# A change to a kernel

A Trainium2 kernel in raw Bass. Each change is traced through the code before it is run; then its result is given, and at the end why.

## The inputs

From the reference program:

~~~python
D_MODEL = 1024
BATCH = 1
SEQ = 1024
DEPTH = 2
DEC_BATCH = 8
DEC_SEQ = 8
PAST_LEN = 8192
PAGE_SIZE = 128
N_EVEN = (DEPTH + 1) // 2
N_ODD = DEPTH // 2
HG_HEADS = 4
HG_KDIM = 128
HG_VDIM = D_MODEL // 2 // HG_HEADS
HG_QDIM = HG_HEADS * HG_KDIM
HG_WIDTH = HG_HEADS * HG_VDIM
MLA_HEADS = 4
QK_NOPE = 128
QK_ROPE = 64
V_HEAD = 128
Q_LORA = 384
KV_LORA = 256
LAT_DIM = KV_LORA + QK_ROPE
MLA_WIDTH = MLA_HEADS * V_HEAD
MLA_SCALE = (QK_NOPE + QK_ROPE) ** -0.5
ROPE_THETA = 10000.0
Q_BLOCK = 128
NEG_BIG = -1e30
TINY = 1e-30
GLA_HEADS = 4
GLA_KEY = D_MODEL // 2
GLA_VAL = D_MODEL
GLA_HK = GLA_KEY // GLA_HEADS
GLA_HV = GLA_VAL // GLA_HEADS
GATE_RANK = 16
GATE_TAU = 16.0
D_FF = 4 * D_MODEL
CHUNK = 64
EPS = 1e-6
EVEN_SPLIT = [HG_QDIM, HG_QDIM, HG_WIDTH, HG_WIDTH, Q_LORA, KV_LORA, QK_ROPE]
EVEN_COLS = sum(EVEN_SPLIT)
ODD_SPLIT = [GLA_KEY, GLA_KEY, GLA_VAL, GLA_VAL, GATE_RANK]
ODD_COLS = sum(ODD_SPLIT)
kernel_name = 'hybrid_hgrn2_mla_gla_decode_step'
~~~

The reference program's inputs, by name, type and shape:

~~~text
x_prompt: float32 [1, 1024, 1024]
x_sample: float32 [8, 8, 1024]
cache_mla: float32 [1, 640, 128, 320]
state_hgrn: float32 [1, 8, 4, 128, 128]
state_gla: float32 [1, 8, 4, 128, 256]
page_table: int32 [8, 64]
norm_mix: float32 [2, 1024]
norm_mlp: float32 [2, 1024]
norm_final: float32 [1024]
w_in_even: float32 [1, 1024, 2752]
lower_bounds: float32 [1, 512]
hgrn_norm: float32 [1, 128]
q_norm: float32 [1, 384]
w_uq: float32 [1, 384, 768]
kv_norm: float32 [1, 256]
w_uk: float32 [1, 4, 256, 128]
w_uv: float32 [1, 4, 256, 128]
w_out_even: float32 [1, 1024, 1024]
w_in_odd: float32 [1, 1024, 3088]
w_alpha2: float32 [1, 16, 512]
b_alpha: float32 [1, 512]
gla_norm: float32 [1, 256]
w_out_odd: float32 [1, 1024, 1024]
w_up: float32 [2, 1024, 4096]
w_down: float32 [2, 4096, 1024]
~~~

## The kernel

This version passes the check below. Parts that the changes do not touch are left out, as marked.

~~~python
import math
from contextlib import ExitStack
import numpy as np
import concourse.bass as bass
from concourse import mybir
F32 = mybir.dt.float32
F32R = mybir.dt.float32r
I32 = mybir.dt.int32
ACT = mybir.ActivationFunctionType
ALU = mybir.AluOpType
AX = mybir.AxisListType
P = 128
D = 1024
KD = D // P
SEQ = 1024
NB, TS = 8, 8
NS = NB * TS
T = SEQ + NS
HEADS = 4
# ... lines 20 to 33 left out
LEVELS = [1, 2, 4, 8, 16, 32, 64]
# ... lines 35 to 60 left out
    def sem(self, name):
        self.sems.append(self.nc.alloc_semaphore(f"{self.name}_{name}"))
        return self.sems[-1]
# ... lines 64 to 67 left out
    def block(self):
        return self.stack.enter_context(self.nc.Block())
# ... lines 70 to 101 stand in the diff
    return pe.matmul(out, w_lo, x_hi, start=False, stop=last, skip_group_check=onto)
def keep_running(pe, K, bank, count):
# ... lines 104 to 108 left out
def load_stage(nc, K, following, second):
    with Stage(nc, "load", K.used) as s:
# ... lines 111 to 117 left out
        def _(sp):
            load_following(sp, K, following, K.first_in)
            fetch(sp, 1)
            sp.dma_start(K.acc[:, 0:KD * P].rearrange("p (k n) -> p k n", n=P), second).then_inc(K.second_in, 16)
# ... lines 122 to 134 left out
def store_stage(nc, K):
    with Stage(nc, "store", K.used) as s:
# ... lines 137 to 141 left out
        turned, squared, rooted, inverted, normed = (s.sem(n) for n in ("turned", "squared", "rooted", "inverted", "normed"))
# ... lines 143 to 149 left out
        def _(pe):
            for tile in range(TILES):
                if tile >= 4:
                    pe.wait_ge(normed, tile - 3)
# ... lines 154 to 169 left out
        def _(dve):
            dve.wait_ge(weight_in, 16)
            for tile in range(TILES):
# ... lines 173 to 178 left out
                dve.scalar_tensor_tensor(out=y[0:n, tile % 4, :], in0=tp[tile % 4][0:n], scalar=rstd[0:n, tile:tile + 1],
                                         in1=weight[0:n, :], op0=ALU.mult, op1=ALU.mult).then_inc(normed, 1)
        @block.sync
        def _(sp):
            sp.dma_start(weight[:], K.norm_final.rearrange("(a d) -> a d", a=1).broadcast_to([P, D])).then_inc(weight_in, 16)
            for tile in range(TILES):
                sp.wait_ge(normed, tile + 1)
# ... lines 186 to 246 left out
class FirstWeights:
# ... lines 248 to 250 left out
    def half(self, i):
        return [v[:, i * 512:(i + 1) * 512] for v in self.views]
# ... lines 253 to 281 left out
    for step in range(KD + LAG):
# ... lines 283 to 301 left out
def mlp_stage(nc, K, name, norm, w_up, w_down, following):
    PAIRS, HALF = FF // (2 * P), T // 2
    C = HALF // 2
    N = len(PRODUCTS)
    at = {p: n for n, p in enumerate(PRODUCTS)}
# ... lines 307 to 317 left out
    STEPS = STEPS_UP + len(DOWN)
# ... lines 319 to 325 left out
    with Stage(nc, name, K.used) as s:
# ... lines 327 to 335 left out
        X = [s.ps(f"X{i}", [P, 2, 512]) for i in range(2)]
        Y, Z = s.ps("Y", [P, 2, 512]), s.ps("Z", [P, 2, 512])
# ... lines 338 to 424 left out
        FIRST_FORMS = {1: (0, 0), 2: (1, 0), 3: (1, 1), B12: (0, 1)}
# ... lines 426 to 493 left out
        def _(act):
# ... lines 495 to 518 left out
            def x_high(p):
                n = place[p]
                for kt in range(4):
                    if p in FIRST_FORMS:
                        odd, half = FIRST_FORMS[p]
# ... lines 524 to 686 left out
        def _(dve):
# ... lines 688 to 691 left out
            def x_low(p):
                n = place[p]
                for kt in range(4):
                    dve.wait_ge(xhi_done, 4 * HIGHS.index(p) + kt + 1)
                    if p in FIRST_FORMS:
                        odd, half = FIRST_FORMS[p]
# ... lines 698 to 703 left out
            def plain_out(m, n):
                part = PARTS[n]
                bank, b, half = {"11": (X[0], b11, 0), "21": (Y, b21, 0), "12": (Z, b12, 1), "22": (X[1], b22, 1)}[part]
# ... lines 707 to 723 left out
            def c_relu(m, p):
                b, half, n = {2: (b11, 0, 0), 7: (b22, 1, 1), 3: (b12, 1, 2)}[p]
# ... lines 726 to 756 left out
            def down_add(v, p):
                i = step_down[v, p]
                g = v % GROUPS
                bank, k, half = {1: (X[v % 2], 0, 0), 2: (Y, 0, 0), 6: (X[v % 2], 0, 1), 5: (Z, 1, 1), 7: (X[v % 2], 1, 1),
# ... lines 761 to 944 left out
def even_stage(nc, K, M):
# ... lines 946 to 949 left out
    at = {name: g for g, name in enumerate(GROUPS)}
# ... lines 951 to 956 left out
    with Stage(nc, "even", K.used) as s:
# ... lines 958 to 960 left out
        bank = [[s.ps(f"bank{i}{c}", [P, 512]) for c in range(NC)] for i in range(2)]
# ... lines 962 to 978 left out
        first = FirstWeights(s, K.first, *(v[:, 0].rearrange("p k n -> p (k n)") for v in (w_hi, w_lo)), hi_done, lo_done)
        s.take_over([K.const_in, K.first_in, K.second_in, *K.x_in])
        second = K.acc[:, 0:KD * P].rearrange("p (k n) -> p k n", n=P)
# ... lines 982 to 1168 left out
def latent_stage(nc, K, M):
# ... lines 1170 to 1183 left out
    at = {name: n for n, (name, _) in enumerate(USES)}
# ... lines 1185 to 1189 left out
    with Stage(nc, "latent", K.used) as s:
# ... lines 1191 to 1207 left out
        def wait_filled(eng, name):
            eng.wait_ge(filled, at[name] + 1)
        def wait_read(eng, name):
            eng.wait_ge(read_dve if USES[at[name]][1] == "D" else read_act, read_at[name])
        def pairs(ap):
# ... lines 1213 to 1230 left out
        def _(pe):
# ... lines 1232 to 1241 left out
            def queries(g):
# ... lines 1243 to 1406 left out
    if step in M.TWICE:
# ... lines 1408 to 1423 left out
        S = [s.ps(f"S{i}", [P, SEQ]) for i in range(2)]
# ... lines 1425 to 1431 left out
        M.levels = K.first[:].bitcast(I32).rearrange("p (l t) -> p l t", l=len(LEVELS) + 1)
# ... lines 1433 to 1598 left out
def even_mix_stage(nc, K, M, following):
    Q = HEADS * TS
    GR, BL = 4, 4
    STEPS = NB * PAGES // (GR * BL)
# ... lines 1603 to 1608 left out
        return 5 if step in M.TWICE else 8
# ... lines 1610 to 1615 left out
    C = SEQ // P
    L, LS, UC = len(LEVELS) + 1, 4, 4
    SLOTS = 2 * STEPS // HEADS
    LEAD = 4
# ... lines 1620 to 1639 left out
        for step in range(STEPS):
# ... lines 1641 to 1648 left out
    at = {name: n for n, (name, _) in enumerate(USES)}
# ... lines 1650 to 1655 left out
    def sigmoids_at(step):
        return any(2 * step + LEAD - SLOTS * h == 14 for h in range(HEADS))
    with Stage(nc, "mix", K.used) as s:
        lat = s.sb("lat", [P, RING - M.AHEAD, ROWF])
        keys = s.sb("keys", [P, 3 * 5 * 256])
# ... lines 1661 to 1668 left out
        hq, logf, hk, hb, soft, q_dec = (K.xT[:, i, :] for i in (M.HQ, M.LOGF, M.HK, M.HB, 4, 5))
        x = [K.xT[:, 6, :], K.xT[:, 7, :]]
        gate_sig, ho = x
        dec = s.sb("dec", [P, 2, T])
        sq, rstd = dec[:, 0, :], dec[:, 1, :]
# ... lines 1674 to 1679 stand in the diff
        levels, starts, own = M.levels, K.acc, s.sb("own", [NS, NB])
        M.kd_more, M.kd_more_in = s.sb("kd_more", [P, 4, LAT]), s.sem("kd_more_in")
        last_dec = s.sb("last_dec", [P, C + NB])
# ... lines 1683 to 1688 stand in the diff
        mask_in, table_in = s.sem("mask_in"), s.sem("table_in")
        kd_in = M.kd_in
# ... lines 1691 to 1705 left out
            "q_silu", "q_ready", "logged", "clamped", "b_made", "k_diff", "expb_out", "k_decay"))
        q_dec_made, k_dec_made, diffed, decayed, x_made, paired, a_out = (s.sem(n) for n in (
# ... lines 1708 to 1714 stand in the diff
            return slice(base + h * P, base + (h + 1) * P)
        def half(ap, m, second):
            n = ap.shape[-1]
            return ap.rearrange("p (n m) -> p n m", m=2 * m)[:, :, m:2 * m] if second else \
                ap.rearrange("p (n m) -> p n m", m=2 * m)[:, :, 0:m]
        def width(n):
            return T if n + 1 < LS else SEQ
# ... lines 1722 to 1743 left out
        def _(sp):
# ... lines 1745 to 1750 left out
            def store_o(h):
                sp.wait_ge(final, h + 1)
# ... lines 1753 to 1763 left out
            def output_gate(h):
                if h:
                    sp.wait_ge(final, h)
                sp.dma_start(gate[:], K.z[row(Z_G, h), :]).then_inc(gate_in, 16)
            def next_query(h):
                sp.wait_ge(x_made, 7 * h + 7)
                sp.wait_ge(paired, L * h + 1)
# ... lines 1771 to 1808 left out
            sp.wait_ge(a_out, L * HEADS)
            load_following(sp, K, following, following_in)
            sp.wait_ge(x_made, 7 * HEADS)
            sp.wait_ge(paired, L * HEADS)
# ... lines 1813 to 1827 left out
        def _(pool):
# ... lines 1829 to 1840 left out
            def difference(h, n):
# ... lines 1842 to 1845 left out
                if n == 1 and h:
                    pool.wait_ge(normed, h)
                if n >= 2:
                    pool.wait_ge(x_made, 7 * h + n - 1)
                w, d = width(n), LEVELS[n]
                blocks = hb[:, 0:w].rearrange("p (n m) -> p n m", m=2 * d)
                pool.tensor_tensor(dec[:, n % 2, 0:w].rearrange("p (n m) -> p n m", m=2 * d), blocks,
                                   blocks[:, :, d - 1:d].broadcast_to([P, w // (2 * d), 2 * d]),
                                   ALU.subtract).then_inc(diffed, 1)
            def own_values(h):
                pool.wait_ge(*emptied(("v", h, 2)))
                if h:
# ... lines 1858 to 1863 stand in the diff
            def slot(n):
                for h in range(HEADS):
                    own_slot = n + LEAD - SLOTS * h
# ... lines 1867 to 1869 left out
                        difference(h, own_slot - 4)
# ... lines 1871 to 1876 stand in the diff
                pool.wait_ge(M.o_stored[i], 16 * HEADS // 2)
# ... lines 1878 to 1880 left out
            for n in range(-2 - LEAD, 0):
# ... lines 1882 to 1889 left out
        def _(pe):
# ... lines 1891 to 1906 left out
            def score(step):
# ... lines 1908 to 1915 left out
                def part(odd, c, j, rows):
# ... lines 1917 to 1927 left out
                    return pe.matmul(out, q[rows, f, b, :], keys[rows, col:col + 256], start=first, stop=last)
                for j in range(GR):
                    part(0, 2, j, slice(0, ROPE))
                for j in range(GR):
                    part(1, 2 if j in turned_groups(M, step) else 0, j, slice(ROPE, P))
# ... lines 1933 to 1945 left out
            def value(step):
# ... lines 1947 to 1951 left out
                for h in range(HEADS):
                    if 2 * (step + 1) == SLOTS * h + 16 - LEAD:
# ... lines 1954 to 1959 stand in the diff
                        end = pe.matmul(O[j * Q:(j + 1) * Q, 0:KV_LORA], pT[:, place[r], j * Q:(j + 1) * Q],
# ... lines 1961 to 1970 left out
            def level(h, li):
                if li == 0:
# ... lines 1973 to 1975 left out
                        pe.wait_ge(h_o_out, h)
# ... lines 1977 to 1991 stand in the diff
                b = bank(("U", h, n))
# ... lines 1993 to 1996 left out
                                    start=True, stop=True)
# ... lines 1998 to 2003 stand in the diff
                    end = pe.matmul(HB[:, c, :], v_tok[:, c, :], a[:, c, :], start=True, stop=(c == 0))
                    if c:
                        end = pe.matmul(HB[:, c, :], state[:, c - 1, :], q_dec[:, c * P:(c + 1) * P], start=False, stop=True)
                end.then_inc(h_valued, 1)
                pe.wait_ge(s0_in, 16 * h + 16)
                pe.wait_ge(gathered, (SLOTS * h + 14 - LEAD) // 2)
                pe.matmul(o_sample, v_tok[0:NS, C, :], a[0:NS, C, 0:NS], start=True, stop=False)
                for bi in range(NB):
                    t = slice(bi * TS, (bi + 1) * TS)
                    end = pe.matmul(o_sample[:, t], s0[:, bi, :], q_dec[:, SEQ + bi * TS:SEQ + (bi + 1) * TS], start=False,
                                    stop=(bi == NB - 1))
                end.then_inc(h_valued, 1)
# ... lines 2016 to 2058 left out
            for step in range(STEPS):
                later = step + 1 < STEPS
# ... lines 2061 to 2076 left out
        def _(act):
            def copy_keys(step, u):
# ... lines 2079 to 2082 left out
                act.activation(keys[:, u * 512:u * 512 + w], bank_of(("k", step, u))[:, 0:w], ACT.Copy).then_inc(read_act, 1)
# ... lines 2084 to 2100 left out
            def sigmoids(h):
                if h:
                    act.wait_ge(f_in, 16 * h)
                if h:
                    act.wait_ge(x_made, 7 * h)
                    act.wait_ge(k_dec_made, h)
                    act.wait_ge(paired, L * (h - 1) + 1)
# ... lines 2108 to 2114 left out
            def gate_sigmoid(h):
                act.wait_ge(gate_in, 16 * h + 16)
                act.wait_ge(paired, L * h + L)
# ... lines 2118 to 2121 left out
            def decay_forms(h):
                if h:
                    act.wait_ge(b_made, h)
                    act.wait_ge(h_valued, 2 * h)
# ... lines 2126 to 2129 left out
            def decays(h, n):
# ... lines 2131 to 2133 left out
                act.activation(half(d, LEVELS[n], True), half(d, LEVELS[n], True), ACT.Exp).then_inc(decayed, 1)
# ... lines 2135 to 2143 left out
            def copy_values(h):
                if h:
                    act.wait_ge(h_valued, 2 * h)
# ... lines 2147 to 2165 left out
            def root(h):
                act.wait_ge(*emptied(("m", h, NC - 1)))
                act.activation(rstd, rstd, ACT.Exp, scale=-0.5).then_inc(rstd_out, 1)
# ... lines 2169 to 2217 left out
            for step in range(STEPS):
                later = step + 1 < STEPS
# ... lines 2220 to 2225 left out
                early = 4 if sigmoids_at(step) else 2
# ... lines 2227 to 2236 left out
        def _(dve):
            def copy_keys(step, u):
# ... lines 2239 to 2242 left out
                dve.tensor_copy(keys[:, u * 512:u * 512 + w], bank_of(("k", step, u))[:, 0:w]).then_inc(read_dve, 1)
# ... lines 2244 to 2281 left out
            def to_chunk_end(h):
# ... lines 2283 to 2285 left out
                for t0, t1, w in ((0, SEQ, P), (SEQ, T, TS)):
                    bl = hb[:, t0:t1].rearrange("p (n m) -> p n m", m=w)
                    end = dve.tensor_tensor(soft[:, t0:t1].rearrange("p (n m) -> p n m", m=w),
                                            bl[:, :, w - 1:w].broadcast_to([P, (t1 - t0) // w, w]), bl, ALU.subtract)
                end.then_inc(k_diff, 1)
            def decayed_queries(h):
# ... lines 2292 to 2295 left out
                dve.tensor_copy(last_dec[:, C:C + NB], q_dec[:, SEQ + TS - 1:T:TS]).then_inc(last_made, 1)
                dve.wait_ge(last_made, h + 1)
# ... lines 2298 to 2303 left out
            def scale(h, n):
                d, w, z = LEVELS[n], width(n), n % 2
                dve.wait_ge(decayed, 7 * h + n + 1)
                if n == 0 and h:
                    dve.wait_ge(gate_made, h)
                if n == 1 and h:
                    dve.wait_ge(ho_stored, 16 * h)
                if n >= 2:
                    dve.wait_ge(paired, L * h + n)
                dve.tensor_tensor(half(x[z][:, 0:w], d, False), half(dec[:, z, 0:w], d, False),
                                  half(hk[:, 0:w], d, False), ALU.mult)
                dve.tensor_tensor(half(x[z][:, 0:w], d, True), half(dec[:, z, 0:w], d, True),
                                  half(hq[:, 0:w], d, True), ALU.mult).then_inc(x_made, 1)
            def keep(h, li):
                dve.wait_ge(paired, L * h + li + 1)
# ... lines 2319 to 2335 stand in the diff
                if li == 0:
                    dve.copy_predicated(a[0:NS, C, 0:NS], levels[0:NS, 0, 0:NS], pair[0]).then_inc(a_out, 1)
                    return
                d = LEVELS[li - 1]
                dve.copy_predicated(half(a[0:NS, C, 0:NS], d, True), half(levels[0:NS, li, 0:NS], d, True),
                                    half(pair[li % 2], d, True)).then_inc(a_out, 1)
            def states(h, n):
                dve.wait_ge(*filled(("U", h, n)))
                b = bank_of(("U", h, n))
                if n == 0 and h:
                    dve.wait_ge(state_stored, 16 * h)
                    dve.wait_ge(h_valued, 2 * h)
# ... lines 2348 to 2356 left out
            def sample_states(h):
                dve.wait_ge(h_valued, 2 * h + 2)
# ... lines 2359 to 2367 left out
            def normalise(h):
                dve.wait_ge(rstd_out, h + 1)
                dve.wait_ge(h_o_out, h + 1)
                dve.scalar_tensor_tensor(out=ho, in0=ho, scalar=w_norm[:, 0:1], in1=rstd, op0=ALU.mult, op1=ALU.mult
                                         ).then_inc(normed, 1)
            def apply_gate(h):
                dve.wait_ge(gate_made, h + 1)
                dve.wait_ge(normed, h + 1)
                dve.tensor_tensor(ho, ho, gate[:], ALU.mult).then_inc(final, 1)
# ... lines 2377 to 2449 left out
            for step in range(STEPS):
                later = step + 1 < STEPS
# ... lines 2452 to 2466 left out
def odd_stage(nc, K, G, following):
# ... lines 2468 to 2473 left out
    at = {name: g for g, name in enumerate(GROUPS)}
# ... lines 2475 to 2480 left out
    LS = 4
# ... lines 2482 to 2500 left out
    with Stage(nc, "odd", K.used) as s:
# ... lines 2502 to 2504 left out
        bank = [[s.ps(f"bank{i}{c}", [P, 512]) for c in range(NC)] for i in range(2)]
# ... lines 2506 to 2524 left out
        diffed, decayed, form_made, last_made, scan_in = (s.sem(n) for n in (
# ... lines 2526 to 2528 left out
        first = FirstWeights(s, K.first, *(v[:, 0].rearrange("p k n -> p (k n)") for v in (w_hi, w_lo)), hi_done, lo_done)
        block = s.block()
        wv = K.w_in_odd[0].rearrange("(k p) n -> p k n", p=P)
        def half(ap, m, second):
            return ap.rearrange("p (n m) -> p n m", m=2 * m)[:, :, m:2 * m] if second else \
                ap.rearrange("p (n m) -> p n m", m=2 * m)[:, :, 0:m]
# ... lines 2535 to 2652 left out
        def _(dve):
# ... lines 2654 to 2694 left out
            def scale(h, n):
# ... lines 2696 to 2711 left out
                dve.tensor_tensor(half(d, m, True), half(d, m, True), half(q[:, 0:w], m, True), ALU.mult).then_inc(form_made, 1)
# ... lines 2713 to 2720 left out
        def _(pool):
            s.clear_used()
            def split(g):
                i = g % 2
                if g == GATE:
                    pool.wait_ge(raw_in[i], 16 * (g // 2 + i))
                    pool.tensor_tensor(w_gate[:, :, 0:GATE_RANK], raw[i][:, :, 0:GATE_RANK],
                                       K.norms[:, 2, :].unsqueeze(2).broadcast_to([P, KD, GATE_RANK]), ALU.mult).then_inc(lo_done, 1)
# ... lines 2729 to 2802 left out
def gla_stage(nc, K, G):
    VC = 2
    V = VC * P
    C = SEQ // P
    L, LS = len(LEVELS) + 1, 4
# ... lines 2808 to 2810 left out
    UC = 512 // V
    SLOTS = L
# ... lines 2813 to 2824 left out
    def banks_in_order():
        uses = []
        for p in range(HEADS + 1):
            for i in range(SLOTS):
# ... lines 2829 to 2832 left out
                if p and i == sample_slot(p):
                    uses.append((("os", p - 1, 0), "A"))
# ... lines 2835 to 2845 left out
    at = {name: n for n, (name, _) in enumerate(USES)}
# ... lines 2847 to 2851 left out
    with Stage(nc, "gla", K.used) as s:
        f = G.f
        v, early_gate = s.sb("v", [P, VC, T]), s.sb("gate", [P, VC, T])
        k_dec, q_dec = s.sb("k_dec", [P, T]), s.sb("q_dec", [P, T + QW - TS])
        o_turned = s.sb("o_turned", [P, 2, V])
# ... lines 2857 to 2867 stand in the diff
        norm_in, cleared, own4_made = s.sem("norm_in"), s.sem("cleared"), s.sem("own4_made")
        k_in, v_in, q_in, gate_in, s0_in = (s.sem(n) for n in ("k_in", "v_in", "q_in", "gate_in", "s0_in"))
# ... lines 2870 to 2876 stand in the diff
        block = s.block()
        def half(ap, m, second):
            return ap.rearrange("p (n m) -> p n m", m=2 * m)[:, :, m:2 * m] if second else \
                ap.rearrange("p (n m) -> p n m", m=2 * m)[:, :, 0:m]
# ... lines 2881 to 2888 left out
        def wait_filled(eng, name):
            eng.wait_ge(filled, at[name] + 1)
# ... lines 2891 to 2898 left out
        def rows(base, h, width=P):
            return slice(base + h * width, base + (h + 1) * width)
        @block.sync
        def _(sp):
            def load_item(h, i):
                n = ITEMS * h + i
                before_h, before = divmod(n - FB, ITEMS)
                sp.wait_ge(paired, L * before_h + max(before - 1, 0) + 1)
# ... lines 2907 to 2919 left out
            def load_queries(h):
                if h:
                    sp.wait_ge(filled, at["os", h - 1, 0] + 1)
                sp.dma_start(q_dec[:, 0:T], K.forms[h, Q_DEC, :, :]).then_inc(q_in, 16)
            def load_gate(h):
                if h + 1 == HEADS:
                    sp.wait_ge(paired, L * HEADS)
                elif h:
                    sp.wait_ge(final, VC * h)
# ... lines 2929 to 2959 left out
        def _(pool):
# ... lines 2961 to 2967 left out
            def own_values(h):
# ... lines 2969 to 2972 left out
                else:
                    for sem, value in zip(G.z_out, G.z_stored):
# ... lines 2975 to 2980 stand in the diff
                sq = sq_of(h)
# ... lines 2982 to 2988 left out
            for p in range(HEADS + 1):
# ... lines 2990 to 2995 stand in the diff
                        store_s0(p - 1)
# ... lines 2997 to 3003 left out
        def _(pe):
# ... lines 3005 to 3008 left out
            def level(h, li):
                if li == 0:
                    wait_item(pe, h, 0)
                    wait_item(pe, h, 1)
                    first, second = item(h, 0), item(h, 1)
# ... lines 3014 to 3023 stand in the diff
                pe.wait_ge(k_in, 16 * h + 16)
# ... lines 3025 to 3050 left out
            def values(h, part):
# ... lines 3052 to 3057 stand in the diff
                    out, of = b[:, n * P:(n + 1) * P], slice(vc * P, (vc + 1) * P)
# ... lines 3059 to 3074 left out
            def sample_values(h):
                b = bank(("os", h, 0))
                pe.wait_ge(a_out, L * h + L)
                wait_read(pe, ("oq", h, 0))
                own_rows = K.ident[:].rearrange("p (j n) -> p j n", n=QW)[:, :, 0:TS]
                for vc in range(VC):
                    out, of = b[:, vc * NS:(vc + 1) * NS], slice(vc * P, (vc + 1) * P)
# ... lines 3082 to 3120 left out
        def _(act):
            def value_out(h, part):
# ... lines 3123 to 3127 left out
                if part == 0 and 2 <= h < HEADS - 1:
                    act.wait_ge(final, VC * (h - 1))
                act.activation(o_of(h)[:, vc, t], b[:], ACT.Copy).then_inc(o_read, 1)
                act.activation(sq_of(h)[:, vc, t], b[:], ACT.Square).then_inc(read_act, 1)
            def sample_out(h):
                b = bank_of(("os", h, 0))[:, 0:VC * NS].rearrange("p (c t) -> p c t", c=VC)
                wait_filled(act, ("os", h, 0))
                if h == HEADS - 1:
                    act.wait_ge(paired, L * HEADS)
                act.activation(o_of(h)[:, :, SEQ:T], b, ACT.Copy)
                act.activation(sq_of(h)[:, :, SEQ:T], b, ACT.Square).then_inc(read_act, 1)
                wait_read(act, ("os", h, 0))
# ... lines 3140 to 3151 left out
            def copy_values(h):
                if h:
                    wait_filled(act, ("os", h - 1, 0))
# ... lines 3155 to 3163 left out
            def gate_silu(h):
                act.wait_ge(*((last_gate_in, 16) if h + 1 == HEADS else (gate_in, 16 * h + 16)))
                act.activation(gate_of(h)[:], gate_of(h)[:], ACT.Silu).then_inc(gate_made, 1)
            def roots(h):
                if h:
                    act.wait_ge(normed, VC * h)
# ... lines 3170 to 3174 left out
                act.activation(rstd[:], rstd[:], ACT.Exp, scale=-0.5).then_inc(rstd_out, 1)
            def queries_out(h):
                wait_filled(act, ("oq", h, 0))
                if h:
                    wait_filled(act, ("os", h - 1, 0))
                act.activation(o_turned[:].rearrange("p m v -> p (m v)"), bank_of(("oq", h, 0))[:], ACT.Copy).then_inc(read_act, 1)
            for p in range(HEADS + 1):
                for i in range(SLOTS):
# ... lines 3183 to 3194 left out
                    if 0 < p < HEADS and i == 7:
                        roots(p - 1)
        @block.vector
        def _(dve):
            def keep(h, li):
                dve.wait_ge(paired, L * h + li + 1)
                a_h = a[:, h % 2, :, :]
                if li == 0:
                    if h >= 2:
# ... lines 3204 to 3215 stand in the diff
                end.then_inc(a_out, 1)
            def states(h, groups):
# ... lines 3218 to 3234 left out
            def sample_states(h):
                wait_filled(dve, ("os", h, 0))
# ... lines 3237 to 3247 left out
            def normalise(h):
                dve.wait_ge(rstd_out, h + 1)
                dve.wait_ge(o_read, 5 * h + 5)
                dve.wait_ge(norm_in, 16)
                for c in range(VC):
                    dve.scalar_tensor_tensor(out=o_of(h)[:, c, :], in0=o_of(h)[:, c, :], scalar=w_norm[:, c:c + 1],
                                             in1=rstd[:], op0=ALU.mult, op1=ALU.mult).then_inc(normed, 1)
            def apply_gate(h):
                dve.wait_ge(gate_made, h + 1)
                for c in range(VC):
                    dve.wait_ge(normed, VC * h + c + 1)
                    dve.tensor_tensor(K.xT[:, VC * h + c, :], o_of(h)[:, c, :], gate_of(h)[:, c, :], ALU.mult).then_inc(final, 1)
# ... lines 3260 to 3277 left out
def even_out_stage(nc, K, M, following):
# ... lines 3279 to 3284 left out
    with Stage(nc, "evenout", K.used) as s:
# ... lines 3286 to 3294 left out
        bank = [[s.ps(f"bank{i}{c}", [P, 512]) for c in range(NC)] for i in range(2)]
# ... lines 3296 to 3304 left out
        first = FirstWeights(s, K.first, *(v[:, 0].rearrange("p k n -> p (k n)") for v in (w_hi, w_lo)), hi_done, lo_done)
# ... lines 3306 to 3432 left out
        def _(pe):
# ... lines 3434 to 3439 left out
            def early(g, k):
# ... lines 3441 to 3508 left out
def odd_out_stage(nc, K, G, following):
    N, VC, LAST = KD, 2, 6
    V = VC * P
    with Stage(nc, "oddout", K.used) as s:
# ... lines 3513 to 3515 left out
        bank = [[s.ps(f"bank{i}{c}", [P, 512]) for c in range(NC)] for i in range(2)]
# ... lines 3517 to 3522 left out
        o_summed, mean_made, logged, rstd_out, normed, final = (s.sem(n) for n in (
            "o_summed", "mean_made", "logged", "rstd_out", "normed", "final"))
        first = FirstWeights(s, K.first, *(v[:, 0].rearrange("p k n -> p (k n)") for v in (w_hi, w_lo)), hi_done, lo_done)
# ... lines 3526 to 3590 left out
        def _(dve):
# ... lines 3592 to 3594 left out
            def normalise(c):
                dve.scalar_tensor_tensor(out=o[:, c, :], in0=o[:, c, :], scalar=G.w_norm[:, c:c + 1],
                                         in1=G.rstd[:], op0=ALU.mult, op1=ALU.mult).then_inc(normed, 1)
            def gate(c):
                dve.wait_ge(normed, c + 1)
                dve.tensor_tensor(K.xT[:, LAST + c, :], o[:, c, :], G.last_gate[:, c, :], ALU.mult).then_inc(final, 1)
# ... lines 3601 to 3608 left out
            dve.wait_ge(rstd_out, 1)
# ... lines 3610 to 3668 left out
        def keep(on, name, shape, dt=F32):
# ... lines 3670 to 3674 left out
        M.HQ, M.LOGF, M.HK, M.HB, M.SIG = 0, 1, 2, 3, 6
# ... lines 3676 to 3694 left out
def second_mixer(nc, K, between, following):
    with ExitStack() as stack:
# ... lines 3697 to 3702 left out
        L = len(LEVELS) + 1
        G.levels = G.starts[:, 0:L * P].bitcast(I32).rearrange("p (l t) -> p l t", l=L)
# ... lines 3705 to 3717 left out
        K.first, K.acc = keep("first", [P, KD * P]), keep("acc", [P, T])
# ... lines 3719 to 3730 left out
def constants():
# ... lines 3732 to 3741 left out
    causal = np.where(t <= s, 0, NEG).astype(f)
    tok, row = np.arange(NS), np.arange(HEADS * TS)
# ... lines 3744 to 3749 stand in the diff
    return dict(c_ident=np.eye(P, dtype=f), c_cos=cos, c_sin=sin, c_rot=rot, c_causal=causal,
                c_newmask=np.where(seen, 0, NEG).astype(f), c_levels=np.stack(pairs, 1).astype(np.int32),
# ... lines 3752 to 3808 left out
~~~

## The check

Each version is built for the chip and then run in the instruction-level simulator with its race detector on. The run must end, and the outputs must be finite and agree with the reference within bounds. A version can fail by a data race, a semaphore race, a deadlock, NaN or inf, wrong values, a read of memory that it has not written, or a refusal by the build. The simulator fills memory that was never written with NaN and refuses most reads of bytes that still belong to an earlier tile.

## Change 1, to the kernel above

~~~diff
--- before.py
+++ after.py
@@ -70,32 +70,36 @@
 def r32(ap):
     return ap.bitcast(F32)
 HALVES = [slice(0, P // 2), slice(P // 2, P)]
-def pair_products(pe, HB, first, second, widest):
+def level_banks(HB):
+    flat = HB.rearrange("p c t -> p (c t)")
+    return [flat[:, i * 512:(i + 1) * 512].rearrange("p (c t) -> p c t", t=P // 2) for i in range(2)]
+def pair_products(pe, bank, first, second, li):
     for c in range(SEQ // P):
-        if widest:
+        if li == len(LEVELS):
             keys, queries = (slice(c * P + b.start, c * P + b.stop) for b in HALVES)
-            end = pe.matmul(HB[HALVES[0], c, HALVES[1]], first[:, keys], second[:, queries], start=True, stop=True)
+            end = pe.matmul(bank[HALVES[0], c, :], first[:, keys], second[:, queries], start=True, stop=True)
         else:
             for b in HALVES:
                 t = slice(c * P + b.start, c * P + b.stop)
-                end = pe.matmul(HB[b, c, b], first[:, t], second[:, t], start=True, stop=True)
+                end = pe.matmul(bank[b, c, :], first[:, t], second[:, t], start=True, stop=True)
     return end
-def keep_pairs(dve, a, levels, HB, li):
+def keep_pairs(dve, a, narrow, levels, bank, li):
     C = SEQ // P
     if li == 0:
-        for b in HALVES:
-            end = dve.copy_predicated(a[b, 0:C, b], levels[b, 0:1, b].broadcast_to([P // 2, C, P // 2]), HB[b, :, b])
-        return end
+        return dve.copy_predicated(narrow, levels[:, 0:1, HALVES[0]].broadcast_to([P, C, P // 2]), bank)
     if li == len(LEVELS):
-        return dve.tensor_copy(a[HALVES[0], 0:C, HALVES[1]], HB[HALVES[0], :, HALVES[1]])
+        return dve.tensor_copy(a[HALVES[0], 0:C, HALVES[1]], bank[HALVES[0]])
     d = LEVELS[li - 1]
     n = P // 2 // (2 * d)
     def later(ap):
         return ap.rearrange("p c (n m) -> p c n m", m=2 * d)[:, :, :, d:2 * d]
-    for b in HALVES:
-        end = dve.copy_predicated(later(a[b, 0:C, b]), later(levels[b, li:li + 1, b]).broadcast_to([P // 2, C, n, d]),
-                                  later(HB[b, :, b]))
-    return end
+    return dve.copy_predicated(later(narrow), later(levels[:, li:li + 1, HALVES[0]]).broadcast_to([P, C, n, d]),
+                               later(bank))
+def spread_pairs(pool, narrow, a, spread, h):
+    early, late = HALVES
+    pool.tensor_scalar(a[late, 0:SEQ // P, late], narrow[late], 1.0, None, ALU.mult).then_inc(spread, 1)
+    pool.wait_ge(spread, 2 * h + 1)
+    pool.memset(narrow[late], 0.0).then_inc(spread, 1)
 def mm3(pe, out, w_hi, w_lo, x_hi, x_lo, first, last, onto=False):
     pe.matmul(out, w_hi, x_hi, start=first, stop=False, skip_group_check=onto)
     pe.matmul(out, w_hi, x_lo, start=False, stop=False, skip_group_check=onto)
@@ -1674,6 +1678,7 @@
         values, gate = s.sb("values", [P, T]), s.sb("gate", [P, T])
         k_tok, v_tok = s.sb("k_tok", [P, C + 1, P]), s.sb("v_tok", [P, C + 1, P])
         a = s.sb("a", [P, C + 1, P])
+        narrow = a[:, 0:C, HALVES[0]]
         state, s0 = s.sb("state", [P, C, P]), s.sb("s0", [P, NB, P])
         v_own = s.sb("v_own", [NS, NB, P])
         pages = nc.alloc_sbuf_tensor_at("mix_pages", [P, NB * P], I32, offset=nc.sbuf_base - 4 * NB * P)[NS:NS + 1, 0:NB * PAGES]
@@ -1683,6 +1688,7 @@
         w_norm, lb = s.sb("w_norm", [P, 1]), M.lb
         KB = [s.ps(f"KB{i}", [P, 512]) for i in range(KT)]
         S, O, HB = s.ps("S", [P, 2, 512]), s.ps("O", [P, 512]), s.ps("HB", [P, C, P])
+        level_bank = level_banks(HB)
         S_both = S[:, :, 0:256]
         pair = [O[0:NS, 256:256 + NS], O[0:NS, 256 + NS:256 + 2 * NS]]
         o_sample = O[:, 256 + 2 * NS:256 + 3 * NS]
@@ -1708,7 +1714,7 @@
             "q_dec_made", "k_dec_made", "diffed", "decayed", "x_made", "paired", "a_out"))
         s_made, h_valued, h_o_out, rstd_out, own_made, us_out = (s.sem(n) for n in (
             "s_made", "h_valued", "h_o_out", "rstd_out", "own_made", "us_out"))
-        gate_made, normed, final, last_made = (s.sem(n) for n in ("gate_made", "normed", "final", "last_made"))
+        gate_made, normed, final, last_made, spread = (s.sem(n) for n in ("gate_made", "normed", "final", "last_made", "spread"))
         s.take_over(M.o_stored)
         block = s.block()
         def row(base, h):
@@ -1858,6 +1864,11 @@
                     pool.wait_ge(*filled(("S", h - 1, 1)))
                 pool.tensor_tensor(v_own[:], v_tok[0:NS, C:C + 1, :].broadcast_to([NS, NB, P]),
                                    own[:].unsqueeze(2).broadcast_to([NS, NB, P]), ALU.mult).then_inc(own_made, 1)
+            def spread_out(h):
+                pool.wait_ge(a_out, L * h + L - 1)
+                if h:
+                    pool.wait_ge(h_valued, 2 * h)
+                spread_pairs(pool, narrow, a, spread, h)
             def gate_silu(h):
                 pool.wait_ge(gate_sigged, h + 1)
                 pool.tensor_tensor(gate[:], gate[:], gate_sig, ALU.mult).then_inc(gate_made, 1)
@@ -1871,6 +1882,7 @@
                     if own_slot == 11:
                         own_values(h)
                     if own_slot == 14:
+                        spread_out(h)
                         gate_silu(h)
             fetch(1)
             for i in range(2):
@@ -1954,6 +1966,8 @@
                         pe.wait_ge(h_o_out, h + 1)
                     if h and 2 * (step + 1) == SLOTS * h + 4 - LEAD:
                         pe.wait_ge(a_out, L * h + 1)
+                    if 2 * (step + 1) == SLOTS * h + 10 - LEAD:
+                        pe.wait_ge(a_out, L * h + LS)
                 for r in range(BL):
                     for j in range(GR):
                         row = r * (KV_LORA if j in turned_groups(M, step) else LAT)
@@ -1977,15 +1991,16 @@
                     first, second = hk, hq
                 else:
                     pe.wait_ge(x_made, 7 * h + li)
-                    pe.wait_ge(a_out, L * h + li)
+                    if L * h + li > 1:
+                        pe.wait_ge(a_out, L * h + li - 1)
                     first = second = x[(li - 1) % 2]
-                for c in range(C):
-                    t = slice(c * P, (c + 1) * P)
-                    end = pe.matmul(HB[:, c, :], first[:, t], second[:, t], start=True, stop=True)
+                end = pair_products(pe, level_bank[li % 2], first, second, li)
                 if li < LS:
                     before = SLOTS * h - LEAD - 1 + (6 + li if li else first_level_at(h))
                     if before // 2:
                         pe.wait_ge(gathered, before // 2)
+                    if li:
+                        pe.wait_ge(a_out, L * h + li)
                     end = pe.matmul(pair[li % 2], first[:, SEQ:T], second[:, SEQ:T], start=True, stop=True)
                 end.then_inc(paired, 1)
             def chunk_states(h, n):
@@ -1998,6 +2013,7 @@
                 end.then_inc(turned, 1)
             def head_values(h):
                 pe.wait_ge(a_out, L * h + L)
+                pe.wait_ge(spread, 2 * h + 2)
                 pe.wait_ge(s_made, C * h + C)
                 pe.wait_ge(q_dec_made, h + 1)
                 for c in range(C):
@@ -2319,17 +2335,11 @@
                 if li == 0:
                     if h:
                         dve.wait_ge(h_valued, 2 * h)
-                    for g in range(2):
-                        dve.copy_predicated(a[:, 4 * g:4 * g + 4, :], levels[:, 0:1, :].broadcast_to([P, 4, P]),
-                                            HB[:, 4 * g:4 * g + 4, :])
+                        dve.wait_ge(spread, 2 * h)
+                    keep_pairs(dve, a, narrow, levels, level_bank[0], 0)
                     return
-                d = LEVELS[li - 1]
-                n = P // (2 * d)
                 dve.wait_ge(a_out, L * h + li)
-                end = dve.copy_predicated(
-                    a[:, 0:C, :].rearrange("p c (n m) -> p c n m", m=2 * d)[:, :, :, d:2 * d],
-                    half(levels[:, li, :], d, True).unsqueeze(1).broadcast_to([P, C, n, d]),
-                    HB[:].rearrange("p c (n m) -> p c n m", m=2 * d)[:, :, :, d:2 * d])
+                end = keep_pairs(dve, a, narrow, levels, level_bank[li % 2], li)
                 if li >= LS:
                     end.then_inc(a_out, 1)
             def keep_pair(h, li):
@@ -2857,11 +2867,13 @@
         early_o, early_sq, rstd = s.sb("o", [P, 2, VC, T]), s.sb("sq", [P, VC, T]), G.rstd
         k_tok, v_tok = s.sb("k_tok", [P, C + 1, P]), s.sb("v_tok", [P, C + 1, V])
         a = s.sb("a", [P, 2, C + 1, P])
+        narrow = [a[:, i, 0:C, HALVES[0]] for i in range(2)]
         state, s0 = s.sb("state", [P, C, V]), s.sb("s0", [P, 2, NB, V])
         v_own = s.sb("v_own", [NS, 4, V])
         levels, own, last_dec = G.levels, G.own, G.last_dec
         own4, w_norm = s.sb("own4", [NS, 4]), G.w_norm
         HB, PB = s.ps("HB", [P, C, P]), s.ps("PB", [P, 512])
+        level_bank = level_banks(HB)
         ring = [s.ps(f"R{i}", [P, 512]) for i in range(RB)]
         pair = [PB[0:NS, 0:NS], PB[0:NS, NS:2 * NS]]
         f_in = [s.sem(f"f_in{i}") for i in range(FB)]
@@ -2870,7 +2882,7 @@
         filled, read_act, read_dve = s.sem("filled"), s.sem("read_act"), s.sem("read_dve")
         paired, a_out, s_made, o_read, o_summed, own_made, us_made = (s.sem(n) for n in (
             "paired", "a_out", "s_made", "o_read", "o_summed", "own_made", "us_made"))
-        rstd_out, gate_made, normed, final = (s.sem(n) for n in ("rstd_out", "gate_made", "normed", "final"))
+        rstd_out, gate_made, normed, final, spread = (s.sem(n) for n in ("rstd_out", "gate_made", "normed", "final", "spread"))
         state_stored = s.sem("state_stored")
         s0_stored, last_gate_in = [s.sem(f"s0_stored{i}") for i in range(2)], s.sem("last_gate_in")
         s.take_over(G.z_out)
@@ -2975,6 +2987,11 @@
                         pool.wait_ge(sem, value)
                 pool.tensor_tensor(v_own[:], v_tok[0:NS, C:C + 1, :].broadcast_to([NS, 4, V]),
                                    own4[:].unsqueeze(2).broadcast_to([NS, 4, V]), ALU.mult).then_inc(own_made, 1)
+            def spread_out(h):
+                pool.wait_ge(a_out, L * h + L - 1)
+                if h >= 2:
+                    wait_filled(pool, ("os", h - 2, 0))
+                spread_pairs(pool, narrow[h % 2], a[:, h % 2], spread, h)
             def sum_squares(h):
                 pool.wait_ge(o_read, 5 * h + 5)
                 wait_read(pool, ("o", h, 3))
@@ -2990,6 +3007,8 @@
                 for i in range(SLOTS):
                     if 0 < p < HEADS and i == 5:
                         sum_squares(p - 1)
+                    if p < HEADS and i == L - 1:
+                        spread_out(p)
                     if p < HEADS and i == min(slot_of("v", p) + 1, SLOTS - 1):
                         own_values(p)
                     if p and i == update_slot(p) + (2 if p < HEADS else 0):
@@ -3014,10 +3033,12 @@
                 else:
                     wait_item(pe, h, li + 1)
                     first = second = item(h, li + 1)
-                if L * h + li:
-                    pe.wait_ge(a_out, L * h + li)
-                end = pair_products(pe, HB, first, second, li == L - 1)
+                if L * h + li > 1:
+                    pe.wait_ge(a_out, L * h + li - 1)
+                end = pair_products(pe, level_bank[li % 2], first, second, li)
                 if li < LS:
+                    if L * h + li:
+                        pe.wait_ge(a_out, L * h + li)
                     end = pe.matmul(pair[li % 2], first[:, SEQ:T], second[:, SEQ:T], start=True, stop=True)
                 end.then_inc(paired, 1)
             def turn_keys(h):
@@ -3052,6 +3073,7 @@
                 vc, side = part // 2, part % 2
                 b = bank(("o", h, part))
                 pe.wait_ge(a_out, L * h + L)
+                pe.wait_ge(spread, 2 * h + 2)
                 pe.wait_ge(q_in, 16 * h + 16)
                 for n in range(4):
                     c = 4 * side + n
@@ -3204,12 +3226,14 @@
                         wait_filled(dve, ("os", h - 2, 0))
                     else:
                         dve.wait_ge(cleared, h + 1)
-                    keep_pairs(dve, a_h, levels, HB, 0)
+                    if h >= 2:
+                        dve.wait_ge(spread, 2 * h - 2)
+                    keep_pairs(dve, a_h, narrow[h % 2], levels, level_bank[0], 0)
                     dve.copy_predicated(a_h[0:NS, C, 0:NS], levels[0:NS, 0, 0:NS], pair[0]).then_inc(a_out, 1)
                     return
                 d = LEVELS[li - 1]
                 dve.wait_ge(a_out, L * h + li)
-                end = keep_pairs(dve, a_h, levels, HB, li)
+                end = keep_pairs(dve, a_h, narrow[h % 2], levels, level_bank[li % 2], li)
                 if li < LS:
                     end = dve.copy_predicated(half(a_h[0:NS, C, 0:NS], d, True), half(levels[0:NS, li, 0:NS], d, True),
                                               half(pair[li % 2], d, True))
@@ -3744,6 +3768,8 @@
     seen = ((tok[None, None, :] // TS == np.arange(NB)[None, :, None])
             & (tok[None, None, :] % TS <= (row % TS)[:, None, None]))
     pairs = [s == t] + [(s // (2 * m) == t // (2 * m)) & (s % (2 * m) < m) & (t % (2 * m) >= m) for m in LEVELS]
+    for level in pairs[:-1]:
+        level[P // 2:, :P // 2] = level[P // 2:, P // 2:]
     starts = np.ones((P, T), f)
     starts[:, 0:SEQ:P] = 0
     starts[:, SEQ::TS] = 0
~~~

### Trace

1. Hunks in order.
   - Helpers: `level_banks` cuts `HB` into two [P, 8, 64] pieces. `pair_products` writes one piece. `keep_pairs` writes `narrow`, except at level 7, which writes `a[early, 0:C, late]`. `spread_pairs` (GpSimd) moves `narrow[late]` to `a[late, :, late]`, then zeroes the source.
   - Mix: adds `narrow`, `level_bank`, semaphore `spread`, `spread_out` at own slot 14, an `a_out` wait in `value`, a looser wait before products, the old wait before the pair matmul, a `spread` wait in `head_values`, and one in `keep`.
   - Gla: the same but for the `a_out` wait in `value`, with two `narrow` views, and `spread_out` at `i == L - 1`.
   - Constants: late rows of levels 0 to 6 repeat their late columns in the early columns.

2. Geometry. `HB` is 8*128*4 = 4096 bytes per partition, two 2 KiB banks. Each flat piece of 512 fp32 is 2048 bytes, viewed as 8 by 64. In mix it follows `KB`, `S` and `O`, all whole banks; in gla it is followed by one whole bank. The Trainium skill's PSUM page forbids two engines in one bank and quadrant at once, and the two pieces are separate banks. One matmul writes 64 columns inside one bank, on partitions 0 to 63 or 64 to 127.

3. Do the masks still pick the right elements? Row 64+i, column 64+j of a level m <= 32 depends only on i and j, since 64 is a multiple of 2m. The constants line copies that block into columns 0 to 63 of the late rows. `pairs[:-1]` excludes m = 64, whose early-late block is all ones; the plain `tensor_copy` there matches. At level 1, d = 1 and n = 32, so every operand of the predicated copy is [P, 8, 32, 1]; at level 6, d = 32, n = 1. The sample masks use `levels[0:NS, li, 0:NS]` with NS = 64, early rows only, so they keep their values.

4. Is anything read from PSUM unwritten? Levels 0 to 6 write both halves of all eight chunks, and the keep reads all of them. Level 7 writes and reads only `HALVES[0]`. Every product has `start=True, stop=True`, so no sum depends on an old bit.

5. Bank reuse, with n = 8h + li. Level n writes bank li%2, last used by level n-2. Products wait `a_out >= n - 1`, which means levels up to n-2 are kept.
   - n = 0 and 1: no wait is needed, as each bank sees its first use.
   - n = 2: waits 1, so level 0 is kept.
   - n = 7: waits 6, so level 5 is kept.
   - n = 8 in gla: waits 7, so level 6 is kept while level 7 may still be read from bank 1.

   L is even, so parity continues over heads. In mix, level 0 of a later head lacks that wait, but `head_values` before it waited `L * h + L`, and `pe.wait_ge(h_o_out, h)` covers the evacuation of `HB`. Level 1 of that head follows in PE order.

6. Does the pair matmul still respect its own bank? Both `pair` slices share `O` (mix) or `PB` (gla). Each one is preceded by the old bound: `if li: pe.wait_ge(a_out, L * h + li)`, or `if L * h + li:` in gla. The DVE therefore finished the previous pair. Mix li = 0 has no such line, as before, and the preceding `head_values` wait covers it for h > 0.

7. Does `value` lose protection on `O` from the looser level wait? SLOTS is 16 and LEAD is 4. From the `gathered` counts, `value(step)` appears to come after slot 2*(step+1). At own slot 10 that is after level 4, whose old wait on 8h+4 proved that pair 3 was read. The new product wait proves only 8h+3. The added `if 2 * (step + 1) == SLOTS * h + 10 - LEAD` waits `L * h + LS` = 8h+4, exactly the lost bound. For h = 0 it fires at step 2; for h = 3 at step 26. At own 12, level 6 has waited 8h+5, which includes pair 3. At own 8, level 2 has the pair wait it had before and the keep of level 2 has not moved, so the hazard there is untouched by the diff; the lines ordering it are left out. A cycle from the new wait would have existed through level 4's old wait.

8. `spread_pairs`: does it see finished data? It waits `a_out >= 8h + 7`, so levels 0 to 6 are kept; each keep from level 1 waits `a_out >= L*h + li`, so the count cannot be reached out of order. Level 7 runs concurrently on partitions 0 to 63, while GpSimd works on 64 to 127: disjoint. The copy covers the whole late square, zeros included, and leaves `a[late, late]` right from a zeroed `narrow`.

9. Copy then clear, on one engine. GpSimd order is no barrier between its cores, but the code puts `pool.wait_ge(spread, 2 * h + 1)` between them. Only the pool increments `spread`, two per head: 1, 2, 3, 4 up to 8. The operands are SBUF fp32 on equal partition ranges starting at 64, and GpSimd touches no PSUM here.

10. Readers and the next head, mix. `head_values` waits `spread >= 2h + 2`, so move and clear are both done, and `a_out >= 8h + 8`. Before the next writes, `keep` at level 0 waits `h_valued >= 2h` and `spread >= 2h`; `spread_out` also waits `h_valued >= 2h`. Old reads and the clear are both ordered.

11. Gla with two copies of `a`. Head 2 uses copy 0 again: DVE waits `spread >= 2h - 2` = 2, head 0's clear; head 3 waits 4. For PE reads, both DVE and pool wait for `("os", h - 2, 0)` filled. `values` waits `2h + 2`. `sample_values` reads only the sample rows of `a`, which the spread never writes. Heads 0 and 1 wait `cleared`; its body is left out, but masked writes in the passing kernel already left the rest of the chunk to that clear.

12. Could the pool wait form a cycle? In mix, `spread_out(h)` needs level 6 at own slot 12, and the `gathered` bound puts `head_values` near own slot 15. GpSimd has `difference(h, 6)` at own slot 10 and `own_values` at 11 behind it already, and `gate_silu`, in the same slot, already needed ACT's `gate_sigmoid`, which waits for pair level 7. So the earlier wait, for level 6 kept, likely asks for less than the next. In gla, `spread_out(p)` at i = 7 follows `sum_squares(p - 1)` at i = 5, and `values(p)` needs it after level 7. `own_values(p)` at i = 7 at the latest may be delayed by level 6 only. Page fetch waits are left out.

13. Form of `HB.rearrange`: the kernel elsewhere indexes first, `HB[:].rearrange`. Tensors are documented as taking a rearrange directly, so it should build. `narrow` and `bank` are access patterns, indexed as others are here.

14. Weighing. No fault was found. The riskiest new access is PE writing `O` in `value` beside the DVE read of pair 3, closed by the wait on `L * h + LS`; next is the GpSimd clear of `narrow[late]`, closed by `spread` waits in both keeps. Residual doubt lies in unseen pool-loop order and the direct rearrange. The forecast is a pass.

Verdict before the run: it passes the check (chance of passing: 83 in 100).

### Result

The version failed with a data race.

~~~text
RaceCondition: Serialization hazard (Pool instruction with Q7 core 4 reading SBUF partitions 64-79 then Pool instruction with Q7 core 0 reading SBUF partitions 64-79): the earlier instruction completes at semaphore $149 >= 32 and engine Pool has only waited for $149 >= 16 when the current instruction issues; two Q7 cores both reading, or both writing, the same 16 SBUF partitions at the same time can corrupt data and hang the Pool engine (seen on trn2 hardware). Make the Pool engine wait for the earlier instruction's completion before it issues the current one.
Earlier instruction:
I-7021 :  PL DMACopy out=[dt.float32@mix_lat_set+7680:[[10240, 128], [1, 1280]]] in=[dt.float32@in_cache_mla_set:[[1280, 20480], [1, 1280]], dt.int32@mla_index_set+22:[[128, 128], [1, 1]], R[Pool_last_index_7019]] queue=qPoolDynamic mode=Copy oob_is_err=True cce_op=AluOpType.bypass single_packet=False ant_dge_precooked=False  update:S[mix_lat_in10]+=16
Current instruction:
I-7041 :  PL TensorScalarPtr wait:S[mix_a_out]>=7 out=[dt.float32@mix_a_set+73792:[[1152, 64], [128, 8], [1, 64]]] in=[dt.float32@mix_a_set+73728:[[1152, 64], [128, 8], [1, 64]], 1] op0=AluOpType.mult reverse0=False op1=AluOpType.bypass reverse1=False apply_transpose=False is_tensor_scalar_addr=False is_scalar_tensor_tensor=False is_tensor_tensor_scan=False negate_second_output=False  update:S[mix_spread]++1
~~~

## Trying a fix

I-7041 is the head 0 copy in `spread_pairs`: its wait is `mix_a_out >= 7`, L - 1, and its operands start at partition 64. Q7 cores are counted from there, so core 0 takes partitions 64-79. I-7021, a Pool gather, has core 4 read its index column on the same partitions. Pool has waited `$149` (likely `mix_lat_in10`) only to 16, not the gather's 32. The `narrow[late]` operands of `spread_pairs` brought this in. Full-width Pool work such as `gate_silu` in mix and `sum_squares` in gla shares the slip, since nothing makes Pool wait for the clear. A repair needs matching cores, another engine or a Pool wait for the earlier instruction's completion. Waiting for gathers would tie Pool to the ring; the DVE already waits `a_out >= L * h + 7` in both level 7 keeps.

~~~diff
--- before.py
+++ after.py
@@ -96,9 +96,9 @@
     return dve.copy_predicated(later(narrow), later(levels[:, li:li + 1, HALVES[0]]).broadcast_to([P, C, n, d]),
                                later(bank))
-def spread_pairs(pool, narrow, a, spread, h):
+def spread_pairs(dve, narrow, a, spread, h):
     early, late = HALVES
-    pool.tensor_scalar(a[late, 0:SEQ // P, late], narrow[late], 1.0, None, ALU.mult).then_inc(spread, 1)
-    pool.wait_ge(spread, 2 * h + 1)
-    pool.memset(narrow[late], 0.0).then_inc(spread, 1)
+    dve.tensor_copy(a[late, 0:SEQ // P, late], narrow[late]).then_inc(spread, 1)
+    dve.wait_ge(spread, 2 * h + 1)
+    dve.memset(narrow[late], 0.0).then_inc(spread, 1)
 def mm3(pe, out, w_hi, w_lo, x_hi, x_lo, first, last, onto=False):
     pe.matmul(out, w_hi, x_hi, start=first, stop=False, skip_group_check=onto)
@@ -1865,9 +1865,4 @@
                 pool.tensor_tensor(v_own[:], v_tok[0:NS, C:C + 1, :].broadcast_to([NS, NB, P]),
                                    own[:].unsqueeze(2).broadcast_to([NS, NB, P]), ALU.mult).then_inc(own_made, 1)
-            def spread_out(h):
-                pool.wait_ge(a_out, L * h + L - 1)
-                if h:
-                    pool.wait_ge(h_valued, 2 * h)
-                spread_pairs(pool, narrow, a, spread, h)
             def gate_silu(h):
                 pool.wait_ge(gate_sigged, h + 1)
@@ -1883,5 +1878,4 @@
                         own_values(h)
                     if own_slot == 14:
-                        spread_out(h)
                         gate_silu(h)
             fetch(1)
@@ -2340,4 +2334,6 @@
                     return
                 dve.wait_ge(a_out, L * h + li)
+                if li == len(LEVELS):
+                    spread_pairs(dve, narrow, a, spread, h)
                 end = keep_pairs(dve, a, narrow, levels, level_bank[li % 2], li)
                 if li >= LS:
@@ -2988,9 +2984,4 @@
                 pool.tensor_tensor(v_own[:], v_tok[0:NS, C:C + 1, :].broadcast_to([NS, 4, V]),
                                    own4[:].unsqueeze(2).broadcast_to([NS, 4, V]), ALU.mult).then_inc(own_made, 1)
-            def spread_out(h):
-                pool.wait_ge(a_out, L * h + L - 1)
-                if h >= 2:
-                    wait_filled(pool, ("os", h - 2, 0))
-                spread_pairs(pool, narrow[h % 2], a[:, h % 2], spread, h)
             def sum_squares(h):
                 pool.wait_ge(o_read, 5 * h + 5)
@@ -3008,6 +2999,4 @@
                     if 0 < p < HEADS and i == 5:
                         sum_squares(p - 1)
-                    if p < HEADS and i == L - 1:
-                        spread_out(p)
                     if p < HEADS and i == min(slot_of("v", p) + 1, SLOTS - 1):
                         own_values(p)
@@ -3234,4 +3223,6 @@
                 d = LEVELS[li - 1]
                 dve.wait_ge(a_out, L * h + li)
+                if li == len(LEVELS):
+                    spread_pairs(dve, narrow[h % 2], a_h, spread, h)
                 end = keep_pairs(dve, a_h, narrow[h % 2], levels, level_bank[li % 2], li)
                 if li < LS:
~~~

No Pool instruction then starts at partition 64 for the spread, so both printed stages lose the core overlap. The DVE copies after `a_out` 8h + 7 and clears after `spread` 2h + 1; PE still waits for 2h + 2, and that wait needs nothing later from PE. Level 7 writes other partitions. The remaining risk is a fault that the early stop hid, such as a bank reuse, a left-out clear of `a` or the order around `O`. Chance of passing: 80 in 100.

The patched version passed the check.

The run confirms that with the copy and clear on DVE no overlap of Q7 cores is reported; the patched version was not run on a chip. It cures the fault in mix. The gla half was not tested alone, and that `sum_squares` spans all partitions is a guess at left-out lines. The reason given above for naming `sum_squares` does not hold. It waits `o_read >= 5 * h + 5`, a count that ACT reaches by copying out the products of `values(h)`, and `values` waits `spread >= 2 * h + 2`. So Pool had waited for that head's clear through PE and ACT. The printed lines do not settle the other order, `sum_squares(p - 1)` at `i == 5` before the copy of `spread_out(p)`. Given up is the overlap of GpSimd's move with DVE work. Keeping it on Pool with operands from partition 64 would need Pool to have waited for the gathers before the copy, and for the clear before `gate_silu`.

## Why change 1 failed

The rule is in the message: two Q7 cores must not both read, or both write, the same 16 SBUF partitions unless Pool waits for the earlier instruction. Before the change the printed Pool compute operands start at partition 0, so each core keeps its own 16 partitions from one instruction to the next.

A chip could be harmed: the hazard is real on trn2, with corrupted data or a hung Pool engine.

The trace in hindsight. Step 9 went wrong. It says "The operands are SBUF fp32 on equal partition ranges starting at 64", and tests only the copy against its own clear. It did not count which core takes 64-79 from that start, and it never compared the pair with its neighbours on Pool. Step 12 did look at the neighbours, but only for a cycle.

The gather's code and waits are left out, yet a printed pair shows the same hazard. At own slot 14, `pool.memset(narrow[late], 0.0)` is followed by `gate_silu`, which writes `gate[:]`, [P, T] from partition 0. Core 0 and then core 4 write partitions 64-79. Pool waits for `spread` only to 2h + 1, and no printed wait makes `gate_sigged` depend on the clear. That pair is likely a second instance; the failing run stopped before it could show one, and the patched version no longer has the pair.

Step 14's "closed by `spread` waits in both keeps" orders DVE after the clear, not Pool's next instruction. The counts in steps 5 and 7 hold.

To carry over. When a change puts a Pool instruction on operands that start at a partition other than 0, recount which core touches each 16 partitions, and compare with the neighbouring Pool instructions, gathers included. Where two different cores both read, or both write, the same 16 partitions, Pool must have waited for the earlier instruction's completion, directly or through another engine. Operands that give those partitions to the same core, or another engine, avoid the overlap instead.
